# A change to a kernel

A Trainium2 kernel in Tile. Each change is traced through the code before it is run; then its result is given, and at the end why.

## The inputs

From the reference program:

~~~python
D_MODEL = 1024
BATCH = 1
SEQ = 256
DEPTH = 1
SSD_EXPAND = 2
SSD_D_INNER = SSD_EXPAND * D_MODEL
SSD_HEAD_DIM = 64
SSD_HEADS = SSD_D_INNER // SSD_HEAD_DIM
SSD_GROUPS = 4
SSD_HEADS_PER_GROUP = SSD_HEADS // SSD_GROUPS
SSD_STATE = 128
SSD_CONV = 4
SSD_CHUNK = 128
SSD_CONV_CH = SSD_D_INNER + 2 * SSD_GROUPS * SSD_STATE
SSD_DT_MIN = 0.001
SSD_DT_MAX = 0.1
DA_HEAD_DIM = 64
DA_HEADS = D_MODEL // (2 * DA_HEAD_DIM)
DA_V_DIM = 2 * DA_HEAD_DIM
DA_WIDTH = DA_HEADS * 2 * DA_HEAD_DIM
Q_BLOCK = 128
N_BRANCH = 2
D_FF = 2816
EPS = 1e-6
IN_SIZES = [SSD_D_INNER, SSD_CONV_CH, SSD_HEADS, DA_WIDTH, DA_WIDTH, DA_WIDTH, N_BRANCH * D_MODEL]
D_IN_PROJ = sum(IN_SIZES)
IN_SPLITS = np.cumsum(IN_SIZES)[:-1].tolist()
kernel_name = "hybrid_ssd_diffattn_macaron_block"
~~~

The reference program's inputs, by name, type and shape:

~~~text
x: float32 [1, 256, 1024]
ffn1_pre_g: float32 [1, 1024]
ffn1_w_gate: float32 [1, 1024, 2816]
ffn1_w_up: float32 [1, 1024, 2816]
ffn1_w_down: float32 [1, 2816, 1024]
ffn1_post_g: float32 [1, 1024]
mix_pre_g: float32 [1, 1024]
w_in: float32 [1, 1024, 10272]
gate_b: float32 [1, 2048]
ssd_conv_w: float32 [1, 4, 3072]
ssd_conv_b: float32 [1, 3072]
ssd_dt_bias: float32 [1, 32]
ssd_A_log: float32 [1, 32]
ssd_D: float32 [1, 32]
ssd_norm_g: float32 [1, 2048]
ssd_w_branch: float32 [1, 2048, 1024]
da_lambda_q1: float32 [1, 64]
da_lambda_k1: float32 [1, 64]
da_lambda_q2: float32 [1, 64]
da_lambda_k2: float32 [1, 64]
da_subln_g: float32 [1, 128]
da_w_branch: float32 [1, 1024, 1024]
w_out: float32 [1, 1024, 1024]
mix_post_g: float32 [1, 1024]
ffn2_pre_g: float32 [1, 1024]
ffn2_w_gate: float32 [1, 1024, 2816]
ffn2_w_up: float32 [1, 1024, 2816]
ffn2_w_down: float32 [1, 2816, 1024]
ffn2_post_g: float32 [1, 1024]
~~~

## The kernel

This version passes the check below. Parts that the changes do not touch are left out, as marked.

~~~python
from contextlib import ExitStack
import concourse.bass as bass
import concourse.tile as tile
from concourse import mybir
from concourse._compat import with_exitstack
F32 = mybir.dt.float32
F32R = mybir.dt.float32r
AF = mybir.ActivationFunctionType
ALU = mybir.AluOpType
AX = mybir.AxisListType
SILU = "silu_and_others"
EXP_LN = "natural_log_exp_and_others"
SIGMOID = "sigmoid_and_others"
P = 128
T = 256
D = 1024
FF = 2816
KD = D // P
EPS = 1e-6
H_SSD = 32
H_ATT = 8
NEG = -1e30
K4_BUFS = 29
K3_BUFS = 4
K2_BUFS = 7
RAW_BUFS = 3
H_PAD, ACS_PAD = 32, 0
AHEAD = 3
WARM = 6
FILL = 2
TAIL = 3
BG_US = 3.15
# ... lines 33 to 39 stand in the diff
@with_exitstack
def tile_hybrid_layer(ctx: ExitStack, tc: tile.TileContext, x, ffn1_pre_g, ffn1_w_gate, ffn1_w_up,
                      ffn1_w_down, ffn1_post_g, mix_pre_g, w_in, gate_b, ssd_conv_w, ssd_conv_b,
                      ssd_dt_bias, ssd_A_log, ssd_D, ssd_norm_g, ssd_w_branch, da_lambda_q1,
                      da_lambda_k1, da_lambda_q2, da_lambda_k2, da_subln_g, da_w_branch, w_out,
                      mix_post_g, ffn2_pre_g, ffn2_w_gate, ffn2_w_up, ffn2_w_down, ffn2_post_g, out):
    nc = tc.nc
    const = ctx.enter_context(tc.tile_pool(name="const", bufs=1))
    sb = ctx.enter_context(tc.tile_pool(name="sb", bufs=1))
    ps = ctx.enter_context(tc.tile_pool(name="ps", bufs=1, space=bass.MemoryType.PSUM))
    dram = ctx.enter_context(tc.tile_pool(name="dram", bufs=1, space=bass.MemoryType.DRAM))
    def k4(shape, name, dt=F32):
        return sb.tile(shape, dt, tag="k4", name=name, bufs=K4_BUFS)
    def k3(shape, name, dt=F32):
        return sb.tile(shape, dt, tag="k3", name=name, bufs=K3_BUFS)
    def k2(shape, name, dt=F32):
        return sb.tile(shape, dt, tag="k2", name=name, bufs=K2_BUFS)
    def jk(shape, name):
        return sb.tile(shape, F32, tag="jk", name=name, bufs=2)
    def tiny(n, name):
        return sb.tile([P, n], F32, tag=f"tiny{n}", name=name, bufs=10 if n > 4 else 16)
    def pj(name):
        return ps.tile([P, 512], F32, tag="pj", name=name, bufs=3)
    def pjt(name):
        return pj(name).rearrange("p (m t) -> p m t", m=2)
    def bg(shape, name):
        return ps.tile(shape, F32, tag="bg", name=name, bufs=5)
    class Quad:
        PLAIN = {1: 0, 2: 2, 3: 3}
        SUMS = {5: (1, 0), 6: (3, 5), 7: (3, 1), 4: (2, 6)}
        def __init__(self, i, products, homes=None):
            self.i, self.sums, self.products, self.homes = i, {}, products, homes
            self.uses = [[p for p in products if p in (1, 5)], [p for p in products if p in (5, 7)],
                         [p for p in products if p in (2, 4)], [p for p in products if p in (3, 6, 7)]]
        def quarter(self, n, p):
            self.uses[n].remove(p)
            return raws[self.i + n // 2][:, :, (n % 2) * 512:(n % 2 + 1) * 512]
        def give_back(self):
            for j in range(2):
                if raws[self.i + j] is not None and not self.uses[2 * j] and not self.uses[2 * j + 1]:
                    raws[self.i + j] = None
                    refill()
        def sum_of(self, p):
            if p not in self.sums:
                n, m = self.SUMS[p]
                m = self.sum_of(m) if p in (6, 4) else self.quarter(m, p)
                t = self.homes(p) if self.homes else k4([P, 2, 512], f"wt{self.i}{p}")
                nc.vector.tensor_sub(t, self.quarter(n, p), m)
                self.sums[p] = t
            return self.sums[p]
        def split(self, p):
            load_to(self.i + 2)
            hi = k4([P, 2, 512], f"wqh{self.i}{p}", F32R)
            src = self.quarter(self.PLAIN[p], p) if p in self.PLAIN else self.sum_of(p)
            nc.scalar.copy(hi, src)
            rest = self.products[self.products.index(p) + 1:]
            for later in rest[:1] + tuple(q for q in rest[1:2] if p == 3 and q == 4):
                if later in self.SUMS:
                    self.sum_of(later)
            lo = k4([P, 2, 512], f"wql{self.i}{p}", F32R)
            nc.vector.tensor_sub(lo, src, hi.bitcast(F32))
            self.give_back()
            return lambda kt: hi[:, kt, :], lambda kt: lo[:, kt, :]
    class Stored(Quad):
        def __init__(self, i, products, at):
            self.i, self.products, self.at = i, products, at
            self.uses = [[p for p in products if at[p][0] == n] for n in range(4)]
        def split(self, p):
            n, part = self.at[p]
            load_to(self.i + n + 1)
            src = part(raws[self.i + n])
            hi, lo = (k4([P, 2, 512], f"wq{x_}{self.i}{p}", F32R) for x_ in "hl")
            nc.scalar.copy(hi, src)
            nc.vector.tensor_sub(lo, src, hi.bitcast(F32))
            self.uses[n].remove(p)
            if not self.uses[n]:
                raws[self.i + n] = None
                refill()
            return lambda kt: hi[:, kt, :], lambda kt: lo[:, kt, :]
    chunks, units, homes = [], [], {}
# ... lines 120 to 135 left out
    def stored_quad(w, k0, products, tag):
        n, first = len(units), len(chunks)
        sums = products[1:3] + products[5:] if products[1] == 6 else products[3:]
        store = dram.tile([P, 4, D], F32, name=f"sums_{tag}{k0}")
        at, todo = {}, [1, 2, *sums[::2]] if sums[0] == 5 else [1, sums[0], 2, sums[2]]
        for i, p in enumerate(todo):
# ... lines 142 to 147 left out
            else:
                j = sums.index(p)
                homes[len(chunks)] = tag
                chunk(store[:, j:j + 2, :], [P, 2, D])
                for o in range(2):
                    at[sums[j + o]] = (i, lambda r, o=o: r[:, o, :].rearrange("p (k c) -> p k c", k=2))
# ... lines 154 to 156 left out
        return w, k0, sums, store
    def stored_sums(w, k0, sums, store):
# ... lines 159 to 163 left out
        for p, n, a, b in ((5, 0, 1, 0), (7, 1, 3, 1), (6, 3, 3, 0), (4, 2, 2, 3)):
            nc.vector.tensor_sub(t[n], t[a], t[b])
            nc.gpsimd.dma_start(store[:, sums.index(p), :], t[n].rearrange("p k c -> p (k c)"))
            yield
    down, QUADS, stored = {}, {}, {}
    for tag, plan in DOWN.items():
        QUADS[tag] = [int(c) for c in plan if c.isdigit()]
        rest = [j for j in range(FF // T) if j // 2 not in QUADS[tag]]
        down[tag] = []
        for i, c in enumerate(plan.replace(" ", "")):
            if c in "qQ":
                down[tag].append((c, int(plan.replace(" ", "")[i + 1])))
            elif c == "p":
                down[tag].append(("p", rest.pop(0)))
    w_in2 = w_in[0]
    Z0, XS0, B0, C0, DT0, Q0, KK0, V0, G0 = 0, 2048, 4096, 4608, 5120, 5152, 6176, 7200, 8224
    def ffn_chunks(tag, wg, wu, wd):
# ... lines 181 to 186 left out
        for kind, j in down[tag]:
            products = LAST if j == QUADS[tag][-1] else FIRST
            if kind == "q":
                quad(wd[0], j * 2 * T, products)
            elif kind == "Q":
# ... lines 192 to 194 left out
    ffn_chunks("f1", ffn1_w_gate, ffn1_w_up, ffn1_w_down)
# ... lines 196 to 204 left out
    for c in range(4):
        t_chunk(w_in2, 0, Q0 + c * T)
# ... lines 207 to 226 left out
    ffn_chunks("f2", ffn2_w_gate, ffn2_w_up, ffn2_w_down)
# ... lines 228 to 230 left out
    def behind(m, what):
        if normed[what] is not None:
# ... lines 233 to 235 left out
    def refill():
        while len(raws) < len(chunks):
            at_home = lambda i: (homes.get(i) is None) == (homes.get(len(raws)) is None)
            if sum(r is not None and at_home(i) for i, r in enumerate(raws)) >= (2 if len(raws) in homes else RAW_BUFS):
# ... lines 240 to 243 left out
    def load_to(n, half_way=None):
        while len(raws) < min(n, len(chunks)):
# ... lines 246 to 255 left out
            for j in range(0, shape[1], nj):
                if half_way is not None and j == shape[1] // 2:
# ... lines 258 to 279 left out
    def split_by_hand(i):
# ... lines 281 to 289 left out
        def done():
            raws[i] = None
            load_to(i + 1 + RAW_BUFS)
        return hi, lo, done
    def split_to(n):
        while len(splits) < min(n, len(units)):
            of, p = units[len(splits)]
            if p is not None:
# ... lines 298 to 301 left out
    def ahead_of(i, n):
        n *= 4
        while n > 0 and i < len(units):
            n -= 4 if units[i][1] is None else 1
            i += 1
        return i
    def take(ahead=AHEAD):
# ... lines 309 to 313 left out
        if p is not None:
# ... lines 315 to 321 left out
    def mm_t(acc, w, act, k0=0, first=True, last=True, ks=range(KD)):
        (wh, wl), (ah, al, _) = w, act
        acc = acc if isinstance(acc, list) else [acc[:, m, :] for m in range(2)]
        for m in range(2):
            cs = slice(m * P, (m + 1) * P)
            for j in ks:
                nc.tensor.matmul(acc[m], wh(j)[:, cs], ah(k0 + j), start=first and j == ks[0], stop=False)
                nc.tensor.matmul(acc[m], wh(j)[:, cs], al(k0 + j), start=False, stop=False)
            for j in ks:
                nc.tensor.matmul(acc[m], wl(j)[:, cs], ah(k0 + j), start=False, stop=last and j == ks[-1])
    def mm_part(acc, w, act, m, part, first):
        (wh, wl), (ah, _, ahl) = w, act
        to, w_, x_ = (acc, wh, ahl) if part == "hi" else (acc[:, :T], wl, ah)
        for j in range(KD):
            nc.tensor.matmul(to, w_(j)[:, m * P:(m + 1) * P], x_(j), start=first and j == 0,
                             stop=not first and j == KD - 1, skip_group_check=True)
    def taken_from(acc, dst, scale=None):
        if scale is None:
# ... lines 340 to 358 left out
    def mm_nat(acc, w, act, k0, first, last, late):
        (wh, wl), (ah, al) = w, act
        pairs = [(ah, wh), (al, wh), (ah, wl)] if late == "w" else [(ah, wh), (ah, wl), (al, wh)]
        terms = [(p, j) for j in range(4) for p in pairs[:2]] if late == "w" else \
            [(p, j) for p in pairs[:2] for j in range(4)]
        terms += [(pairs[2], j) for j in range(4)]
        for i, ((a, b), j) in enumerate(terms):
            nc.tensor.matmul(acc, a(k0 + j), b(j), start=first and i == 0, stop=last and i == 11)
    def mm_both(accs, w, acts, k0, first, last, between={}, by_pairs=False):
        wh, wl = w
        of = lambda n, w_, j: [(b, acts[b][n], w_, j) for b in range(2)]
        los = [of(0, wl, j) for j in range(4)]
        if by_pairs:
            terms = []
            for j in (0, 2):
                terms += of(0, wh, j) + of(0, wh, j + 1) + of(1, wh, j) + of(1, wh, j + 1) + los[j] + los[j + 1]
        else:
            his = [[(b, a, wh, j) for b in range(2) for a in acts[b]] for j in range(4)]
            terms = his[0] + his[1] + los[0] + his[2] + los[1] + his[3] + los[2] + los[3]
        for i, (b, x_, w_, j) in enumerate(terms):
            nc.tensor.matmul(accs[b], x_(k0 + j), w_(j), start=first and j == 0 and w_ is wh and x_ is acts[b][0],
                             stop=last and j == 3 and w_ is wl)
# ... lines 381 to 390 left out
    def act(*args, **kw):
        a = nc.scalar.activation(*args, **kw)
        if act_fence[0] is not None:
# ... lines 394 to 447 left out
    for name, v in (("mx", mix_pre_g), ("f2", ffn2_pre_g),
# ... lines 449 to 491 left out
        return lambda j: parts[j // 4][0][:, j % 4, :], lambda j: parts[j // 4][1][:, j % 4, :]
    def square(ss, b, q, tag, eng=None):
        src = h[:, b, halves[q]]
        if eng is nc.vector:
            nc.vector.scalar_tensor_tensor(jk([P, 512], f"sq_{tag}{b}{q}"), src, 1.0 / D, src, ALU.mult,
                                           ALU.mult, accum_out=ss[:, q:q + 1])
        else:
            sum_sq(ss[:, q:q + 1], src, 1.0, f"sq_{tag}{b}{q}")
    def rms(b, tag):
        ss = tiny(2, f"ss_{tag}{b}")
        for q in range(2):
            square(ss, b, q, tag)
        return rstd_of(ss, 1.0, f"r_{tag}{b}")
    def unit(b, q, r, tag, eng):
        un = k2([P, 512], f"un_{tag}{b}{q}")
        last_unit[0] = eng.tensor_scalar(un, h[:, b, halves[q]], r, None, ALU.mult).ins
        return un
    def diag(r, tag):
        dr = k2([P, P], f"dr_{tag}")
        last_pool[0] = nc.gpsimd.tensor_scalar(dr, ident, r, None, ALU.mult).ins
        return dr
    def on_rows(rb, dr, tag):
        nc.tensor.matmul(rb, ones, dr, start=True, stop=True)
        rbs = k2([P, P], f"rbs_{tag}")
        nc.scalar.copy(rbs, rb)
        return rbs
    def rescaled(pus, rbs, g, tag):
        out = []
        for q in range(2):
            us = k2([P, 4, P], f"us_{tag}{q}")
            for i in range(4):
                nc.vector.scalar_tensor_tensor(us[:, i, :], pus[q][:, i, :], g(q * 4 + i), rbs, ALU.mult,
                                               ALU.mult)
            out.append(us)
        return out
    def set_u(b, us):
        for q in range(2):
            split(*in_u(b)(q), us[q])
    def norm_half(n, b, q, acc, pg, fold, tag, cs=slice(0, 512)):
        if "ss" not in n:
            n["ss"] = tiny(2, f"sp_{tag}{b}")
        sum_sq(n["ss"][:, q:q + 1], acc[:, cs], fold, f"jp_{tag}{b}{q}")
        if q == 0 and fold > 1.0:
            n["e"] = tiny(1, f"ep_{tag}{b}")
            nc.vector.tensor_scalar(n["e"], n["ss"][:, 0:1], fold * EPS, None, ALU.add)
        if ("og", q) not in n:
            n["og", q] = k2([P, 512], f"og_{tag}{b}{q}")
        n["mul"] = nc.vector.tensor_tensor(n["og", q][:, cs], acc[:, cs], pg[:, halves[q]][:, cs], ALU.mult).ins
    def norm_quarters(n, b, q, acc, pg, fold, tag, parts, tail):
        ss, e = tiny(1, f"sq_{tag}{b}"), tiny(1, f"eq_{tag}{b}")
        og = n["og", q] = k2([P, 512], f"og_{tag}{b}{q}")
        def add(i):
            return nc.vector.tensor_tensor(acc[:, parts[i]], tail[i], acc[:, parts[i]], ALU.add)
        def gain(i):
            return nc.vector.tensor_tensor(og[:, parts[i]], acc[:, parts[i]], pg[:, halves[q]][:, parts[i]], ALU.mult)
        add(0)
        sum_sq(ss, acc[:, parts[0]], fold, f"jq_{tag}{b}{q}")
        act(e, ss, AF.Identity, bias=n["e"])
        n["e"] = e
        first = gain(0)
        tc.add_manual_dep(add(1).ins, first.ins.name, order, reason="the third quarter first")
        last = acc[:, parts[1]]
        nc.vector.scalar_tensor_tensor(jk([P, 512], f"jp_{tag}{b}{q}")[:, :256], last, fold / D, last, ALU.mult,
                                       ALU.mult, accum_out=n["ss"][:, q:q + 1])
        gain(1)
    def rstd_act(ss, e, name):
        r = tiny(1, name)
        act(r, ss[:, 1:2], AF.Ln, bias=e)
        act(r, r, AF.Exp, scale=-0.5)
        return r
    def norm_end(n, b, fold, tag):
        if fold > 1.0:
            r = rstd_act(n["ss"], n["e"], f"rp_{tag}{b}")
            n["exp"] = act_last[0]
        else:
            r = rstd_of(n["ss"], fold, f"rp_{tag}{b}")
        for q in range(2):
            hq = h[:, b, halves[q]]
            n["h"] = nc.vector.scalar_tensor_tensor(hq, n["og", q], r, hq, ALU.mult, ALU.add).ins
    def load_gain(v, name):
        pg = k4([P, D], name)
        nc.gpsimd.dma_start(pg, v[0].partition_broadcast(P))
        return pg
    def mm_n(acc, acts, ready, turned, begun=lambda: None, pairs=None, begin=True, taken_all=lambda: None, norms=None,
             half=lambda b, q: None, quarters=(), tail=None):
        pairs = pairs or range(len(acts) // 2)
        n = len(pairs)
        held = []
        def one(i, w, parts, late=True, others=True, cs=slice(0, 512), to=None):
            wh, wl = w
            for kt in range(2):
                ah, al = acts[2 * pairs[i] + kt]
                for b, qs in parts:
                    ts = slice(b * P, (b + 1) * P)
                    for x_, w_ in ((ah, wh), (al, wh), (ah, wl)):
                        if not (late if kt == 1 and w_ is wl else others):
                            continue
                        for q in qs:
                            nc.tensor.matmul(acc[b][q][:, cs] if to is None else to, x_[:, ts],
                                             w_(kt)[:, halves[q]][:, cs],
                                             start=to is not None and kt == 0 and x_ is ah and w_ is wh or
                                             begin and i == 0 and kt == 0 and x_ is ah and w_ is wh,
                                             stop=i == (n - 2 if quarters and b and q and to is None else n - 1)
                                             and kt == 1 and w_ is wl)
                if i == 0:
                    begun()
        for i in range(n):
            w = take(min(n - i, AHEAD))
            if i < n - TAIL:
                one(i, w, ((0, (0, 1)), (1, (0, 1))))
            else:
                held.append((i, w))
        taken_all()
        own_order(PE)
        for q in range(2):
            for i, w in held:
                one(i, w, ((0, (q,)),), late=not norms or q == 1 or i < n - 1)
                if norms and q == 1 and i == n - TAIL:
                    one(*held[-1], ((0, (0,)),), others=False)
                    half(0, 0)
                    normed["lo"] = norms[0]["mul"]
            if not norms or q == 1:
                half(0, q)
        ready(0)
        split_to(ahead_of(taken[0], AHEAD - 2))
        if norms:
            normed["lo"] = norms[0]["h"]
        split_to(ahead_of(taken[0], AHEAD - 1))
        for q in range(2):
            for i, w in held:
                if q == 1 and i == n - TAIL + (1 if norms else 0):
                    turned()
                if quarters and q == 1 and i == n - 1:
                    for cs, to in zip(quarters, tail):
                        one(i, w, ((1, (q,)),), cs=cs, to=to)
                else:
                    one(i, w, ((1, (q,)),))
            half(1, q)
        if not norms:
            split_to(ahead_of(taken[0], AHEAD))
        ready(1)
        if norms:
            if len(splits) < len(units):
                steps = split_steps()
                normed["lo"] = norms[1]["mul"]
                next(steps)
                normed.update(lo=norms[1]["h"], cast=norms[1]["exp"])
                for _ in steps:
                    pass
            normed.update(unit_done)
    def sums_of(g, even, odd):
        bs = (slice(0, P), slice(P, T))
        v = k4([P, 4, 2, P], f"sv{g}")
        full = g in (0, 3)
        hi, lo = ((k4 if full else k3)([P, 4 if full else 3, 2, P], f"s{n}{g}", F32R) for n in "hl")
        more = None if full else k2([P, 2, 2, P], f"s4{g}", F32R)
        nc.vector.tensor_tensor(v[:, 0], even[:, :, bs[1]], odd[:, :, bs[1]], ALU.add)
        nc.vector.tensor_sub(v[:, 2], even[:, :, bs[0]], even[:, :, bs[1]])
        nc.vector.tensor_sub(v[:, 1], v[:, 0], even[:, :, bs[0]])
        nc.vector.tensor_sub(v[:, 3], odd[:, :, bs[0]], v[:, 1])
        if full:
            split(hi, lo, v)
            return tuple([x_[:, i] for i in range(4)] for x_ in (hi, lo))
        split(hi, lo, v[:, 0:3])
        split(more[:, 0], more[:, 1], v[:, 3])
        return ([hi[:, i] for i in range(3)] + [more[:, 0]], [lo[:, i] for i in range(3)] + [more[:, 1]])
    def of_piece(p, kt, acts, sh, sl):
        if p in (1, 2, 4):
            k, b = {1: (0, 0), 2: (2, 0), 4: (2, 1)}[p]
            return [x_[:, b * P:(b + 1) * P] for x_ in acts[k + kt]]
        return [x_[{5: 0, 6: 1, 7: 2, 3: 3}[p]][:, kt, :] for x_ in (sh, sl)]
    def mm_mixed(acts, sums, turn_next, half, done, turned):
        at = {1: "a", 6: "a", 7: "a", 4: "a", 2: "b", 5: "d", 3: "d"}
        banks = {"a": pj("acc_mxa")}
        begun = set()
        sh, sl = sums
        p1, u2, p5, c4 = (k2([P, 512], f"{n}_mx") for n in ("p1", "u2", "p5", "c4"))
        def mm(o, x_, w_, stop):
            nc.tensor.matmul(banks[o], x_, w_, start=o not in begun, stop=stop, skip_group_check=True)
            begun.add(o)
        def piece(p, w):
            o, (wh, wl) = at[p], w
            if o not in banks:
                banks[o] = bg([P, 512], f"acc_mx{o}")
            for kt in range(2):
                ah, al = of_piece(p, kt, acts[:4], sh, sl)
                for x_, w_ in ((ah, wh), (al, wh), (ah, wl)):
                    mm(o, x_, w_(kt), kt == 1 and w_ is wl and p in (1, 5, 6, 7))
        def plain(b, q, i):
            o, (wh, wl) = (("b", "d"), ("a", "e"))[b][q], ws[i]
            for kt in range(2):
                ah, al = (x_[:, b * P:(b + 1) * P] for x_ in acts[4 + 2 * i + kt])
                for x_, w_ in ((ah, wh), (al, wh), (ah, wl)):
                    mm(o, x_, w_(kt)[:, halves[q]], i == 1 and kt == 1 and w_ is wl)
        split_to(taken[0] + 8)
        piece(1, take(0))
        nc.scalar.copy(p1, banks["a"])
        piece(2, take(0))
        piece(6, take(0))
        nc.scalar.copy(u2, banks["a"])
        turn_next()
        split_to(taken[0] + 6)
        piece(5, take(0))
        nc.scalar.copy(p5, banks["d"])
        turn_next()
        w3, w7 = take(0), take(0)
        ws = [take(0) for _ in range(2)]
        w4 = take(0)
        plain(0, 0, 0)
        piece(3, w3)
        split_to(taken[0] + 1)
        steps = split_steps()
        next(steps)
        plain(0, 1, 0)
        plain(0, 0, 1)
        half(0, 0, banks["b"], p1)
        plain(0, 1, 1)
        half(0, 1, banks["d"], u2)
        normed["lo"] = done(0)
        for _ in steps:
            pass
        piece(7, w7)
        nc.vector.tensor_tensor(c4, banks["a"], p5, ALU.add)
        banks["e"] = pj("acc_mxe")
        plain(1, 1, 0)
        plain(1, 1, 1)
        half(1, 1, banks["e"], c4)
        turned()
        piece(4, w4)
        for i in range(2):
            plain(1, 0, i)
        half(1, 0, banks["a"], None)
        normed["lo"] = done(1)
    def mm_quads(acts, sums, tag):
        bank = {p: bg([P, 512], f"acc_{tag}p{p}") for p in (2, 3, 5, 4, 8)}
        bank.update({p: pj(f"acc_{tag}p{p}") for p in (1, 6, 7)})
        acc = [[bank[2], bank[3]], [bank[4], bank[8]]]
        begun, n_quads = set(), max(n for n, (kind, j) in enumerate(down[tag]) if kind in "qQ") + 1
        opened.add(tag)
        refill()
        of_quads = down[tag][:n_quads]
        def mm(p, x_, w_, last):
            nc.tensor.matmul(bank[p], x_, w_, start=p not in begun, stop=last and p in (1, 5, 6, 7))
            begun.add(p)
        for n, (kind, j) in enumerate(of_quads):
            last = n == n_quads - 1
            if kind == "p":
                wh, wl = take()
                for kt in range(2):
                    ah, al = acts[2 * j + kt]
                    for b in range(2):
                        ts = slice(b * P, (b + 1) * P)
                        for x_, w_ in ((ah, wh), (al, wh), (ah, wl)):
                            for q in range(2):
                                p = ((2, 3), (4, 8))[b][q]
                                mm(p, x_[:, ts], w_(kt)[:, halves[q]], False)
                continue
            sh, sl = sums[j]
            for p in LAST if last else FIRST:
                wh, wl = take()
                for kt in range(2):
                    ah, al = of_piece(p, kt, acts[4 * j:4 * j + 4], sh, sl)
                    for x_, w_ in ((ah, wh), (al, wh), (ah, wl)):
                        mm(p, x_, w_(kt), last and kt == 1 and w_ is wl)
            sums[j] = None
        p1, u2, u3, u4, c4 = (k2([P, 512], f"{n}_{tag}") for n in ("p1", "u2", "u3", "u4", "c4"))
        add = lambda o, a, b: nc.vector.tensor_tensor(o, a, b, ALU.add)
        def combine():
            nc.scalar.copy(p1, bank[1])
            m = add(u2, bank[6], p1)
            tc.add_manual_dep(m.ins, last_wlo[0].name, order, reason="behind the last chunk's weights")
            add(u3, bank[7], u2)
            add(u4, bank[5], u2)
            add(c4, bank[5], u3)
        return acc, [[p1, u4], [u3, c4]], combine, [j for kind, j in down[tag][n_quads:]]
    class Norm:
        def __init__(self, tag, g):
            self.tag, self.g, self.pus = tag, g, []
            new_u(tag)
            self.to0 = in_u(0)
            self.left, self.r0 = [], None
        def block0(self):
            for q in range(2):
                self.turn0(q)
            if self.r0 is None:
                self.r0 = rms(0, self.tag)
        def turn0(self, q):
            self.pus.append(turn(0, q, h[:, 0, halves[q]], self.g, self.to0, self.tag))
        def unit1(self, scalar):
            if scalar:
                ss, e = tiny(2, f"ss_{self.tag}1"), tiny(1, f"e_{self.tag}1")
                square(ss, 1, 0, self.tag)
                nc.scalar.activation(e, ss[:, 0:1], AF.Identity, bias=eps_c)
                square(ss, 1, 1, self.tag)
                r = rstd_act(ss, e, f"r_{self.tag}1")
                unit_done["cast"] = act_last[0]
            else:
                r = rms(1, self.tag)
            self.un = [unit(1, q, r, self.tag, nc.vector) for q in range(2)]
            unit_done["lo"] = last_unit[0]
        def turn1(self, q):
            turn(1, q, self.un[q], self.g, in_u(1), self.tag)
        def products(self, evict, at):
            ws = [take(1) for _ in range(4)]
            normed.update(lo=None, cast=None)
            n = 0
            for b in range(2):
                act = of_block(self.to0 if b == 0 else in_u(1))
                for i in range(2):
                    acc = pj(f"pn_{self.tag}{b}{i}")
                    for c in range(2):
                        mm_nat(acc, ws[2 * i + c], act, c * 4, c == 0, c == 1, "u")
                        n += 1
                        for f in at.get(n, ()):
                            f()
                    if b == 1:
                        evict(b, i, acc, None)
                    else:
                        self.left.append(lambda i=i, acc=acc: evict(0, i, acc, self.r0))
            free_order()
        def turns1(self):
            for q in range(2):
                self.turn1(q)
        def settle(self):
            for f in self.left:
                f()
            self.left.clear()
        def rescale(self):
            rbs = on_rows(bg([P, P], f"rb_{self.tag}"), diag(self.r0, self.tag), self.tag)
            set_u(0, rescaled(self.pus, rbs, self.g, self.tag))
    ov = out[0].rearrange("(b p) d -> p b d", p=P)
    def store(b):
        for q, eng in enumerate((nc.sync, nc.scalar)):
            eng.dma_start(ov[:, b, halves[q]], h[:, b, halves[q]])
    def ffn(post_v, tag, ready, turned, then, products):
        gu = []
        gh = k4([P, 4, T], f"gh_{tag}0", F32R)
        gl = k4([P, 4, T], f"gl_{tag}0", F32R)
        gu += [(gh[:, m, :], gl[:, m, :]) for m in range(4)]
        sgs = []
        def evict(b, i, acc, r):
            if i == 0:
                sgs.append(k2([P, 512], f"sg_{tag}b{b}"))
                act(sgs[b], acc, AF.Silu, scale=1.0 if r is None else r)
            elif r is None:
                nc.vector.tensor_tensor(sgs[b], acc, sgs[b], ALU.mult)
            else:
                nc.vector.scalar_tensor_tensor(sgs[b], acc, r, sgs[b], ALU.mult, ALU.mult)
        def back(b):
            bs = slice(b * P, (b + 1) * P)
            pt_ = bg([P, 4, P], f"pt_{tag}{b}")
            for m in range(4):
                nc.tensor.transpose(pt_[:, m, :], sgs[b][:, m * P:(m + 1) * P], ident)
            if 0 in QUADS[tag]:
                nc.scalar.copy(first[0][:, :, bs], pt_)
            split(gh[:, :, bs], gl[:, :, bs], pt_)
        first = [k4([P, 4, T], f"g0_{tag}")] if 0 in QUADS[tag] else []
        products(evict, back)
        back(1)
        del sgs
        then()
        sums = {}
        ahead = [step for job in stored.get(tag, ()) for step in (job, None, None, None, None)]
        under_way = []
        def store_sums(n):
            for _ in range(n):
                job = ahead.pop(0)
                if job is not None:
                    under_way[:] = [stored_sums(*job)]
                next(under_way[0])
        for j in range(2, FF // T):
            if j % 2 == 0:
                gh = k4([P, 4, T], f"gh_{tag}{j}", F32R)
                gl = k4([P, 4, T], f"gl_{tag}{j}", F32R)
            o = (j % 2) * 2
            gu += [(gh[:, o + m, :], gl[:, o + m, :]) for m in range(2)]
            sg = k2([P, 2, T], f"sg_{tag}{j}")
            mm_runs(sg, f"pg_{tag}{j}", take(), act_u, 0)
            act(sg, sg, AF.Silu)
            if stored.get(tag):
                store_sums({4: 1, 6: 1, 8: 1}.get(j, 0))
            su = k2([P, 2, T], f"su_{tag}{j}")
            mm_runs(su, f"pup_{tag}{j}", take(), act_u, 1)
            nc.vector.tensor_tensor(sg, su, sg, ALU.mult)
            split(gh[:, o:o + 2, :], gl[:, o:o + 2, :], sg)
            if j // 2 in QUADS[tag]:
                if j % 2:
                    sums[j // 2] = sums_of(j // 2, even, sg)
                else:
                    even = sg
            if first:
                sums[0] = sums_of(0, first[0][:, :2, :], first[0][:, 2:, :])
                del first[0]
            if stored.get(tag):
                store_sums({2: 1, 4: 2, 5: 0, 6: 3, 8: 1}.get(j, 0))
        act_table(EXP_LN)
        acc, rest, combine, pairs = mm_quads(gu, sums, tag)
        pg = load_gain(post_v, f"pg_{tag}")
        norms = [{}, {}]
        quarters = (slice(0, 256), slice(256, 512)) if tag == "f2" else ()
        tail = [pj(f"tail{i}")[:, :256] for i in range(len(quarters))]
        def half(b, q):
            parts = quarters if b == 1 and q == 1 and quarters else (slice(0, 512),)
            r = rest[b][q]
            for cs in parts:
                behind(nc.vector.tensor_tensor(r[:, cs], acc[b][q][:, cs], r[:, cs], ALU.add), "lo")
            if len(parts) > 1:
                norm_quarters(norms[b], b, q, r, pg, 4.0, tag, parts, tail)
            else:
                norm_half(norms[b], b, q, r, pg, 4.0, tag)
        def done(b):
            norm_end(norms[b], b, 4.0, tag)
            ready(b)
        mm_n(acc, gu, done, turned, pairs=pairs, begin=False,
             taken_all=combine, norms=norms, half=half, quarters=quarters, tail=tail)
    new_u("f1")
    raw_u = [k4([P, 2, 2, 2, P], f"raw_u{n}", F32R) for n in range(4)]
    gain_f = lambda j: cols_f[:, j:j + 1]
    pus = [None] * 4
    ss_all = tiny(4, "ss_f")
    ss_f = [ss_all[:, 2 * b:2 * b + 2] for b in range(2)]
    def raised(n):
        pus[n] = pu = bg([P, 2, 2, P], f"pu_f1{n}")
        for i in range(2):
            for b in range(2):
                nc.tensor.transpose(pu[:, i, b, :], h[:, b, (2 * n + i) * P:(2 * n + i + 1) * P], ident)
    def raw_hi(n):
        for i in range(2):
            nc.scalar.activation(raw_u[n][:, i, 0], pus[n][:, i], AF.Identity, scale=gain_f(2 * n + i))
    def raw_lo(n):
        for i in range(2):
            nc.vector.scalar_tensor_tensor(raw_u[n][:, i, 1], pus[n][:, i], gain_f(2 * n + i),
                                           raw_u[n][:, i, 0].bitcast(F32), ALU.mult, ALU.subtract)
    raised(0)
    warm(FILL)
    hi0, lo0, done0 = split_by_hand(0)
    hi0(nc.vector.tensor_copy, 0)
    raw_hi(0)
    hi0(nc.vector.tensor_copy, 1)
    raw_lo(0)
    square(ss_f[0], 0, 0, "f1")
    lo0(0)
    lo0(1)
    def first_products(evict, back):
        acts = [tuple(lambda k, b=b, n=n: raw_u[k // 2][:, k % 2, n, b, :] for n in range(2)) for b in range(2)]
        acc = [[pj(f"pn_f1{b}0") for b in range(2)], None]
        r_all, dr = tiny(2, "r_f1"), []
        r = [r_all[:, b:b + 1] for b in range(2)]
        hi1, lo1, done1 = split_by_hand(1)
        def second():
            raised(1)
            hi0(nc.vector.tensor_copy, 2)
            raw_hi(1)
            hi0(nc.vector.tensor_copy, 3)
            raw_lo(1)
            lo0(2)
            lo0(3)
            done0()
            square(ss_f[1], 1, 0, "f1")
            square(ss_f[1], 1, 1, "f1")
            square(ss_f[0], 0, 1, "f1", nc.vector)
            for b in (1, 0):
                nc.gpsimd.tensor_scalar(r[b], ss_f[b][:, 0:1], ss_f[b][:, 1:2], EPS, ALU.add, ALU.add)
            last_pool[0] = nc.gpsimd.tensor_tensor(r_all, r_all, nhalves, ALU.pow).ins
        def third():
            raised(2)
            raw_hi(2)
            hi1(nc.scalar.copy, 0, 2)
            raw_lo(2)
        def fourth():
            raised(3)
            lo1(0, 2)
            raw_hi(3)
            raw_lo(3)
            hi1(nc.scalar.copy, 2, 2)
            for b in range(2):
                dr.append(k2([P, P], f"dr_f1{b}"))
                nc.scalar.activation(dr[b], ident, AF.Identity, scale=r[b])
            lo1(2, 2)
            done1()
        mm_both(acc[0], take(1), acts, 0, True, False, {4: second, 16: third, 20: fourth}, True)
        rbs = k2([P, 2, P], "rbs_f1")
        us = [k4([P, 4, T], f"us_f1{q}") for q in range(2)]
        ws = []
        def rescaled_by(n):
            for i in range(2):
                o = us[n // 2][:, n % 2 * 2 + i, :].rearrange("p (b t) -> p b t", b=2)
                nc.vector.scalar_tensor_tensor(o, pus[n][:, i], gain_f(2 * n + i), rbs, ALU.mult, ALU.mult)
        def rows():
            rb = bg([P, 2, P], "rb_f1")
            for b in range(2):
                nc.tensor.matmul(rb[:, b, :], ones, dr[b], start=True, stop=True)
            nc.scalar.copy(rbs, rb)
            rescaled_by(0)
            ws.append(take(1))
            for n in range(1, 4):
                rescaled_by(n)
        mm_both(acc[0], take(1), acts, 4, False, True, {12: rows}, True)
        acc[1] = [pj("pn_f101"), bg([P, 512], "pn_f111")]
        for b in range(2):
            evict(b, 0, acc[0][b], r[b])
        mm_both(acc[1], ws[0], acts, 0, True, False)
# ... lines 994 to 996 left out
        mm_both(acc[1], w, acts, 4, False, True)
# ... lines 998 to 1011 left out
    def next_norm(tag, name, early=False):
        g = lambda j: cols_a[:, col[name] + j:col[name] + j + 1]
        made = []
        def ready(b):
# ... lines 1016 to 1021 left out
        return made, ready, lambda: made[0].block0()
    made, ready, turned = next_norm("mx", "mx")
    ffn(ffn1_post_g, "f1", ready, turned, gains, first_products)
# ... lines 1025 to 1061 left out
    def evict_v(b, c, acc, r):
        if r is None:
# ... lines 1064 to 1072 left out
    for jj in range(2):
        for a in (uh, ul):
            for i in range(4):
                k = i * 2 + jj
                nc.tensor.matmul(pdt[i * H_SSD:(i + 1) * H_SSD, :], wdt[:, k, :], a(k).bitcast(F32),
                                 start=jj == 0 and a is uh, stop=jj == 1 and a is ul)
# ... lines 1079 to 1142 left out
        acc = k2([P, 2, T], f"bc{i}")
# ... lines 1144 to 1161 left out
    def ssd_work(groups):
        for g in groups:
# ... lines 1164 to 1193 left out
            for c in (3, 2, 1, 0):
                for keys in range(2):
                    for i in range(2):
# ... lines 1197 to 1200 left out
                        if last is not None:
# ... lines 1202 to 1208 left out
    def ssd_norm(groups):
# ... lines 1210 to 1238 left out
        while todo or under_way:
            if todo and len(under_way) < 2:
                under_way.append(todo.pop(0))
            for w in list(under_way):
                us = next(w, None)
                if us is None:
# ... lines 1245 to 1252 left out
    class Head:
# ... lines 1254 to 1279 left out
        def combine(self):
# ... lines 1281 to 1339 left out
    def att_work():
        pairs = [Pair(hp) for hp in range(H_ATT // 2)]
        heads = [Head(hd, pairs[hd // 2]) for hd in range(H_ATT)]
        for n in range(H_ATT // 2 + 2):
# ... lines 1344 to 1351 left out
            if n == 3:
                pairs[0].turn()
# ... lines 1354 to 1356 left out
            for head in here:
                head.combine()
                yield 1.3
            yield BREAK
            if old:
                for head in old:
                    head.values()
                pairs[n - 1].norm()
                if n == 4:
                    pairs[2].turn()
# ... lines 1367 to 1369 left out
            if n in (3, 5):
                pairs[n - 2].turn()
                yield 0.8
    class Background:
# ... lines 1374 to 1377 left out
        def run(self, us):
            self.due += us
            while self.due > 0 and self.q:
                step = next(self.q[0], STOP)
                if step is STOP:
                    self.q.pop(0)
                elif step is BREAK:
# ... lines 1385 to 1456 left out
    while yl[3] is None:
# ... lines 1458 to 1467 left out
    def turn_merged(n):
        for q, b, t in merges[:n]:
            if len(turned_halves) == q:
                turned_halves.append([k4([P, 4, T], f"m{x_}{q}", F32R) for x_ in "hl"])
# ... lines 1472 to 1477 left out
            if q == 0:
                for i, x_ in enumerate(plain_mg):
                    nc.scalar.copy(x_[:, :, bs], pt[:, 2 * i:2 * i + 2, :])
# ... lines 1481 to 1503 left out
    made, ready, turned = next_norm("f2", "f2", True)
    norms_mx = [{}, {}]
    def half_mixed(b, q, acc, rest):
        if rest is not None:
            nc.vector.tensor_tensor(rest, acc, rest, ALU.add)
            acc = rest
        norm_half(norms_mx[b], b, q, acc, pg, 1.0, "mxp")
    def mixed(b):
        norm_end(norms_mx[b], b, 1.0, "mxp")
        ready(b)
        return norms_mx[b]["h"]
    mm_mixed(mg, sums_mg[0], lambda: turn_merged(1), half_mixed, mixed, turned)
    norm = made[0]
    ffn(ffn2_post_g, "f2", store, lambda: None, lambda: None, lambda evict, back: norm.products(
# ... lines 1518 to 1525 left out
def kernel(**inputs):
# ... lines 1527 to 1533 left out
    for name in _INS:
        a = _np.ascontiguousarray(inputs[name])
        arrays[f"in_{name}_dram"] = a
        args.append(nc.dram_tensor(f"in_{name}_dram", a.shape, _mybir.dt.from_np(a.dtype), kind="ExternalInput").ap())
    for i, (shape, dtype) in enumerate(_OUTS):
        dt = _mybir.dt.from_np(_np.dtype(dtype))
        args.append(nc.dram_tensor(f"out_{i}_dram", shape, dt, kind="ExternalOutput").ap())
# ... lines 1541 to 1545 left out
~~~

## The check

Each version is built for the chip and then run in the instruction-level simulator with its race detector on. The run must end, and the outputs must be finite and agree with the reference within bounds. A version can fail by a data race, a semaphore race, a deadlock, NaN or inf, wrong values, a read of memory that it has not written, or a refusal by the build. The simulator fills memory that was never written with NaN and refuses most reads of bytes that still belong to an earlier tile. Tile gives a tile its slot at its first write; tiles of one tag take their slots in the order in which the code first writes them, while other ready work may be reordered; a deadlock over slots is found when the kernel is built.

## Change 1, to the kernel above

~~~diff
--- before.py
+++ after.py
@@ -33,7 +33,7 @@
 QK_US = 2.4
 GATE_US = 1.75
 SSD_US = 1.55
-DOWN = {"f1": "q1 p q2 p q3 ppp", "f2": "q1 p q2 p q3 ppp"}
+DOWN = {"f1": "q1 p q2 p q3 ppp", "f2": "q1 Q2 q3 Q0 ppp"}
 FIRST, LAST = (1, 2, 3, 5, 7, 6, 4), (1, 6, 7, 2, 3, 5, 4)
 MIXED = (1, 2, 6, 5, 3, 7, 4)
 BREAK, STOP = object(), object()
~~~

### Trace

1. The diff has one hunk, one line. `DOWN["f2"]` goes from "q1 p q2 p q3 ppp" to "q1 Q2 q3 Q0 ppp"; f1 is unchanged. It touches `QUADS["f2"]`, `down["f2"]`, the weight chunk stream, the `sums_f2…` DRAM tiles, the tag k4 through `sums_of`, the tile `g0_f2`, and the PSUM banks of `mm_quads` and `mm_n` in the second FFN.

2. Parsing. `QUADS["f2"]` = [1, 2, 3, 0]. `rest` keeps j in 0..10 with j // 2 outside that list: 8, 9, 10. The stripped plan "q1Q2q3Q0ppp" gives (q,1), (Q,2), (q,3), (Q,0), (p,8), (p,9), (p,10). Coverage is 4 quads of two chunks plus 3, which is 11 of 11. `products = LAST if j == QUADS[tag][-1]` gives LAST to quad 0. In `mm_quads`, `n_quads` is 3 + 1 = 4 and `last` holds at n = 3, again quad 0. Consumption matches the stream.

3. Are the stored sums right? For FIRST, `sums` = (5,7,6,4) and todo = [1,2,5,6]; for LAST, `sums` = (6,7,5,4) and todo = [1,6,2,5]. The pairs read by `store[:, j:j + 2, :]` are (5,7),(6,4) and (6,7),(5,4), in product order. In `stored_sums`, t0 = t1-t0, t1 = t3-t1, t3 = t3-t0, t2 = t2-t3: exactly products 5, 7, 6, 4 of `SUMS`. Closed by that tuple.

4. Does `store_sums` run out of steps or leave some? Two jobs give 10 entries. The middle call uses 1 at j = 4, 6, 8; the end call uses 1, 2, 0, 3, 1 at j = 2, 4, 5, 6, 8. The sum is 10, so all eight DRAM writes are traced before `mm_quads` executes `opened.add(tag)`. How `refill` and `load_to` use `opened` stands in left-out lines; no failure is shown there.

5. Who writes quad 0's activations? `first` allocates `g0_f2`; `back(b)` copies `pt_` into `first[0][:, :, bs]` for both blocks. At j = 2, `sums[0] = sums_of(0, ...)` reads both halves, then `del first[0]` empties the list. `full = g in (0, 3)` puts these sums in k4, while groups 1 and 2 take the four k3 slots. The k4 total depends on left-out allocations, so it cannot be formed.

6. Which banks does `mm_quads` start? `start=p not in begun` is evaluated per bank. The four quads run products 1, 2, 3, 5, 7, 6, 4, thus banks 1 to 7. Bank 8 is reached only through `p = ((2, 3), (4, 8))[b][q]`, inside `if kind == "p"`. Under the old plan (p,0) came second and began bank 8. Under the new plan `of_quads` = [q1, Q2, q3, Q0] has no "p". Bank 8 therefore gets no matmul and no start here.

7. Does `mm_n` start it? `acc` = [[2, 3], [4, 8]], so bank 8 is `acc[1][1]`. The call passes `begin=False` and pairs [8, 9, 10]. The flag is `start=to is not None and ... or begin and i == 0 ...`. For b = 1, q = 1, at i = 0 and 1, `to` is None and `begin` is False, so start is False on all 12 matmuls (2 pairs × 2 kt × 3 terms). The third pair, i = 2, goes to `tail` with its own start, which lies in other banks. Nothing printed memsets bank 8 either.

8. What do those matmuls add to? The Trainium skill's PSUM page says a matmul without the first flag accumulates where the written bit is set and overwrites where it is clear, and that a new group lacking the flag adds onto whatever is there. Bank 8 is a `bg` slot, one of five, reused. All five are taken by banks 2, 3, 5, 4 and 8, with bank 8 written last. Earlier `bg` tiles include `pt_f2…`, fp32 transposes filling 512 columns, `rb` and two of the `mm_mixed` accumulators; such writes set the bits. VectorE or ScalarE reads do not clear them. Old finite values thus join the down product.

9. Does the stale sum reach an output? `half(1, 1)` does `tensor_tensor(r[:, cs], acc[b][q][:, cs], r[:, cs], ALU.add)` with `acc[1][1]`; the result goes through the norm into `h[:, 1, 512:1024]` and `store(1)`. The row statistics also take it, so all of block 1 moves. The simulator might instead treat the accumulation as a read of an earlier tile's bytes; but the accumulate is part of a write, and the later VectorE read sees bytes the new tile wrote.

10. Ranking. The missing start on bank 8 is certain on every schedule. The likeliest form is finite wrong values in rows 128 to 255; a refusal of stale bytes comes second. Slot pressure on k4 and the hidden loading lines remain only possible. Forecast: wrong values.

Verdict before the run: it gives wrong values (chance of passing: 5 in 100).

### Result

The version read memory that it had not written, or went out of bounds.

~~~text
RuntimeError: Attempt to read data for psum tensor acc_f2p8_6747 (id: 251) accessed memory that's potentially conflicting with
  - pup_f2101_6702 (line 66, id: 246)
~~~

## Trying a fix

Step 7 found this fault. The message's `acc_f2p8_6747` (id 251) is bank 8; its first matmul, unstarted, reads bytes of `pup_f2101_6702` (id 246, line 66, the `bg` tag). Bank 8 alone needs a start in `mm_n`; banks 2, 3 and 4 hold quad products.

~~~diff
--- before.py
+++ after.py
@@ -591,5 +591,6 @@
                                              w_(kt)[:, halves[q]][:, cs],
                                              start=to is not None and kt == 0 and x_ is ah and w_ is wh or
-                                             begin and i == 0 and kt == 0 and x_ is ah and w_ is wh,
+                                             (begin is True or (b, q) in (begin or ())) and
+                                             i == 0 and kt == 0 and x_ is ah and w_ is wh,
                                              stop=i == (n - 2 if quarters and b and q and to is None else n - 1)
                                              and kt == 1 and w_ is wl)
@@ -903,5 +904,6 @@
             norm_end(norms[b], b, 4.0, tag)
             ready(b)
-        mm_n(acc, gu, done, turned, pairs=pairs, begin=False,
+        unopened = () if any(kind == "p" for kind, _ in down[tag][:-len(pairs)]) else ((1, 1),)
+        mm_n(acc, gu, done, turned, pairs=pairs, begin=unopened,
              taken_all=combine, norms=norms, half=half, quarters=quarters, tail=tail)
     new_u("f1")
~~~

For f2 no "p" precedes the last quad, so `unopened` holds (1, 1) and the first of bank 8's 12 full-width matmuls starts it, once. For f1 the tuple is empty and nothing changes. Banks 2, 3 and 4 keep their quad products. No tile is added, and the build already passed. What remains is a fault that the stopped run hid: the stored sums' DRAM traffic, or the bounds with a fourth quad. A pass is likely. Chance of passing: 87 in 100.

The patched version passed the check.

The pass confirms that the missing start on bank 8 was the fault and that no other fault hid behind it in this check. The patched version was not run on a chip. The patch cures: the first matmul there now carries a start, and the four quads and both stored ones stay, so nothing is given up. `((1, 1),)` is written by hand; `mm_quads` could instead report banks missing from its set `begun`.

## Why change 1 failed

The deciding rule is the Trainium skill's PSUM page: a matmul without `first_mm` adds where the written bit is set, so an accumulator whose group is never started takes in what its slot held before wherever that bit is still set. Until the change, the "p" right after q1 in the f2 plan started this bank, as it still does for f1. On a chip (not run), stale sums would be added silently.

The trace in hindsight. Steps 6 and 7 reached the cause; step 9 misjudged how it shows. It raised the refusal and closed it with "the accumulate is part of a write, and the later VectorE read sees bytes the new tile wrote". That assumed an accumulation reads nothing. Step 8 had just stated the opposite in substance: where the bit is set, the matmul adds onto what is there, which needs the old value. The check "refuses most reads of bytes that still belong to an earlier tile", so the first such matmul most likely stops the run before `half(1, 1)`, and finite wrong values can never be compared. Step 10 inherited the error: it ranked finite wrong values first and the refusal second, so the forecast of failure was right but its form was wrong.

Step 8 listed `pt_f2…`, `rb` and two of the `mm_mixed` accumulators as earlier owners but did not name the FFN loop just before, which calls `mm_runs(su, f"pup_{tag}{j}", take(), act_u, 1)` up to j = 10; the refusal came from one of its tiles. The count of 12 matmuls and the `begin=False` reading hold. The slot pressure on k4 and the stored sums, left open in steps 4, 5 and 10, did no harm: the patched version keeps both and passed.

To carry over. When a change drops or moves matmuls, check that the first matmul into every PSUM accumulator still carries the start or follows one that does so for its group. If it does not, and nothing has yet written those bytes through the new tile, treat it as a read of the old tile wherever the written bit is set; this check refuses such a read before any values are compared.
